# A change to a kernel

A Trainium2 kernel in raw Bass for eight cores. Each change is traced through the code before it is run; then its result is given, and at the end why.

## The reference

~~~python
import math
import jax, jax.numpy as jnp
from jax import lax
import numpy as np
D_MODEL = 1024
BATCH = 8
SEQ = 4096
DEPTH = 2
N_MIXERS = 2
CHUNK = 128
D_FF = 2816
A_WIDTH = 2 * D_MODEL
A_GROUPS = 8
A_GROUP_DIM = A_WIDTH // A_GROUPS
B_HEADS = 4
B_QK_DIM = D_MODEL // B_HEADS
B_V_DIM = 2 * B_QK_DIM
B_V_WIDTH = B_HEADS * B_V_DIM
ROPE_BASE = 10000.0
ALPHA = float((2 * DEPTH) ** 0.25)
BETA = float((8 * DEPTH) ** -0.25)
N_A = (DEPTH + 1) // 2
N_B = DEPTH // 2
LN_EPS = 1e-5
GN_EPS = 1e-6
kernel_name = "deepnorm_macaron_gmlp_retention_hybrid"
def layer_norm(x, g, b):
    xf = x.astype(jnp.float32)
    mu = jnp.mean(xf, axis=-1, keepdims=True)
    var = jnp.mean(jnp.square(xf - mu), axis=-1, keepdims=True)
    y = (xf - mu) * lax.rsqrt(var + LN_EPS)
    return (y * g.astype(jnp.float32) + b.astype(jnp.float32)).astype(x.dtype)
def swiglu(x, w_gate, w_up, w_down):
    return (jax.nn.silu(x @ w_gate) * (x @ w_up)) @ w_down
def chunked_spatial_gating(x, w_in, ln_g, ln_b, w_s, b_s, w_out):
    B, S, _ = x.shape
    nc = S // CHUNK
    z = jax.nn.gelu(x @ w_in, approximate=False)
    u, v = jnp.split(z, 2, axis=-1)
    v = layer_norm(v, ln_g, ln_b)
    v = v.reshape(B, nc, CHUNK, A_GROUPS, A_GROUP_DIM)
    causal = jnp.tril(jnp.ones((CHUNK, CHUNK), dtype=bool))
    w = jnp.where(causal[None], w_s, jnp.zeros((), w_s.dtype)).astype(v.dtype)
    mixed = jnp.einsum('gts,bcsgd->bctgd', w, v)
    mixed = mixed + b_s.T.astype(v.dtype)[None, None, :, :, None]
    gated = u * mixed.reshape(B, S, A_WIDTH)
    return gated @ w_out
def rotary(x, pos):
    half = x.shape[-1] // 2
    inv = ROPE_BASE ** (-jnp.arange(half, dtype=jnp.float32) / half)
    ang = pos.astype(jnp.float32)[:, None] * inv[None, :]
    cos = jnp.cos(ang)[None, :, None, :].astype(x.dtype)
    sin = jnp.sin(ang)[None, :, None, :].astype(x.dtype)
    x1, x2 = x[..., :half], x[..., half:]
    return jnp.concatenate([x1 * cos - x2 * sin, x1 * sin + x2 * cos], axis=-1)
def retention(x, w_in, w_out):
    B, S, _ = x.shape
    nc = S // CHUNK
    proj = x @ w_in
    q, k, v, g = jnp.split(proj, [D_MODEL, 2 * D_MODEL, 2 * D_MODEL + B_V_WIDTH], axis=-1)
    pos = jnp.arange(S)
    q = rotary(q.reshape(B, S, B_HEADS, B_QK_DIM), pos).astype(jnp.float32)
    k = (rotary(k.reshape(B, S, B_HEADS, B_QK_DIM), pos).astype(jnp.float32)
         * (B_QK_DIM ** -0.5))
    v = v.reshape(B, S, B_HEADS, B_V_DIM).astype(jnp.float32)
    log_gamma = jnp.log1p(-jnp.exp2(-5.0 - jnp.arange(B_HEADS, dtype=jnp.float32)))
    idx = jnp.arange(CHUNK, dtype=jnp.float32)
    rel = idx[:, None] - idx[None, :]
    intra_decay = jnp.where(rel >= 0,
                            jnp.exp(log_gamma[:, None, None] * jnp.maximum(rel, 0.0)),
                            0.0)
    query_decay = jnp.exp(log_gamma[:, None] * (idx + 1.0))[None, :, :, None]
    key_decay = jnp.exp(log_gamma[:, None] * (CHUNK - 1.0 - idx))[None, :, :, None]
    chunk_decay = jnp.exp(log_gamma * CHUNK)[None, :, None, None]
    def to_chunks(t):
        return t.reshape(B, nc, CHUNK, B_HEADS, t.shape[-1]).transpose(1, 0, 3, 2, 4)
    def step(state, inp):
        qi, ki, vi = inp
        scores = jnp.einsum('bhtd,bhsd->bhts', qi, ki) * intra_decay[None]
        inner = jnp.einsum('bhts,bhsv->bhtv', scores, vi)
        cross = jnp.einsum('bhtd,bhdv->bhtv', qi, state) * query_decay
        new_state = state * chunk_decay + jnp.einsum('bhsd,bhsv->bhdv', ki * key_decay, vi)
        return new_state, inner + cross
    state0 = jnp.zeros((B, B_HEADS, B_QK_DIM, B_V_DIM), jnp.float32)
    _, y = lax.scan(step, state0, (to_chunks(q), to_chunks(k), to_chunks(v)))
    y = y.transpose(1, 0, 3, 2, 4).reshape(B, S, B_HEADS, B_V_DIM)
    mu = jnp.mean(y, axis=-1, keepdims=True)
    var = jnp.mean(jnp.square(y - mu), axis=-1, keepdims=True)
    y = ((y - mu) * lax.rsqrt(var + GN_EPS)).reshape(B, S, B_V_WIDTH).astype(x.dtype)
    return (jax.nn.silu(g) * y) @ w_out
def setup_inputs(seed: int = 0) -> dict:
    key = jax.random.key(seed)
    ks = jax.random.split(key, 16)
    f32 = jnp.float32
    nrm = lambda k, shape, scale: jax.random.normal(k, shape, f32) * scale
    x = jax.random.normal(ks[0], (BATCH, SEQ, D_MODEL), f32)
    ln_g = 1.0 + nrm(ks[1], (DEPTH, 3, D_MODEL), 0.1)
    ln_b = nrm(ks[2], (DEPTH, 3, D_MODEL), 0.02)
    ffn_w_gate = nrm(ks[3], (DEPTH, 2, D_MODEL, D_FF), D_MODEL ** -0.5)
    ffn_w_up = nrm(ks[4], (DEPTH, 2, D_MODEL, D_FF), D_MODEL ** -0.5)
    ffn_w_down = nrm(ks[5], (DEPTH, 2, D_FF, D_MODEL), BETA * D_FF ** -0.5)
    a_w_in = nrm(ks[6], (N_A, D_MODEL, 2 * A_WIDTH), D_MODEL ** -0.5)
    a_ln_g = 1.0 + nrm(ks[7], (N_A, A_WIDTH), 0.1)
    a_ln_b = nrm(ks[8], (N_A, A_WIDTH), 0.02)
    a_w_s = nrm(ks[9], (N_A, A_GROUPS, CHUNK, CHUNK), CHUNK ** -0.5)
    a_b_s = 1.0 + nrm(ks[10], (N_A, A_GROUPS, CHUNK), 0.1)
    a_w_out = nrm(ks[11], (N_A, A_WIDTH, D_MODEL), BETA * A_WIDTH ** -0.5)
    b_w_in = nrm(ks[12], (N_B, D_MODEL, 2 * D_MODEL + 2 * B_V_WIDTH), D_MODEL ** -0.5)
    b_w_out = nrm(ks[13], (N_B, B_V_WIDTH, D_MODEL), BETA * B_V_WIDTH ** -0.5)
    return {"x": x, "ln_g": ln_g, "ln_b": ln_b,
            "ffn_w_gate": ffn_w_gate, "ffn_w_up": ffn_w_up, "ffn_w_down": ffn_w_down,
            "a_w_in": a_w_in, "a_ln_g": a_ln_g, "a_ln_b": a_ln_b,
            "a_w_s": a_w_s, "a_b_s": a_b_s, "a_w_out": a_w_out,
            "b_w_in": b_w_in, "b_w_out": b_w_out}
def reference(x, ln_g, ln_b, ffn_w_gate, ffn_w_up, ffn_w_down,
              a_w_in, a_ln_g, a_ln_b, a_w_s, a_b_s, a_w_out,
              b_w_in, b_w_out):
    for i in range(DEPTH):
        f = swiglu(x, ffn_w_gate[i, 0], ffn_w_up[i, 0], ffn_w_down[i, 0])
        x = layer_norm(ALPHA * x + 0.5 * f, ln_g[i, 0], ln_b[i, 0])
        j = i // N_MIXERS
        if i % N_MIXERS == 0:
            h = chunked_spatial_gating(x, a_w_in[j], a_ln_g[j], a_ln_b[j],
                                       a_w_s[j], a_b_s[j], a_w_out[j])
        else:
            h = retention(x, b_w_in[j], b_w_out[j])
        x = layer_norm(ALPHA * x + h, ln_g[i, 1], ln_b[i, 1])
        f = swiglu(x, ffn_w_gate[i, 1], ffn_w_up[i, 1], ffn_w_down[i, 1])
        x = layer_norm(ALPHA * x + 0.5 * f, ln_g[i, 2], ln_b[i, 2])
    return x
~~~

## The kernel

This version passes the check below. Parts that the changes do not touch are left out, as marked.

~~~python
import math
from collections import deque
from contextlib import ExitStack
import numpy as np
import concourse.bass as bass
import concourse.mybir as mybir
from concourse.bass_utils import run_bass_kernel_spmd
F32 = mybir.dt.float32
BF16 = mybir.dt.bfloat16
I32 = mybir.dt.int32
AF = mybir.ActivationFunctionType
ALU = mybir.AluOpType
AX = mybir.AxisListType
D = 1024
SEQ = 4096
NB = 8
DFF = 2816
KD = D // 128
KF = DFF // 128
DEPTH = 2
ALPHA = float((2 * DEPTH) ** 0.25)
LN_EPS = 1e-5
GN_EPS = 1e-6
CELL = 256
SLOT_BYTES = 8192
NSLOT = 8
NLOW = 6
NXB = 9
T = 1024
NT = SEQ // T
NC = T // 128
NG = T // 512
GAMMAS = [1.0 - 2.0 ** (-5.0 - h) for h in range(4)]
LOG_GAMMAS = [math.log1p(-(2.0 ** (-5.0 - h))) for h in range(4)]
class Tl:
    def __init__(self, ap, space, c0, c1):
        self.ap = ap
        self.space = space
        self.c0 = c0
        self.c1 = c1
    def cells(self):
        return [(self.space, c) for c in range(self.c0, self.c1)]
class Many:
    def __init__(self, ap, parts):
        self.ap = ap
        self.parts = parts
        self.space = parts[0].space
    def cells(self):
        return [c for p in self.parts for c in p.cells()]
class Eng:
    def __init__(self, prog, name, is_pe=False):
        self.prog = prog
        self.name = name
        self.is_pe = is_pe
        self.q = []
        self.sem = prog.new_sem(name)
        self.cnt = 0
        self.known = {}
class Prog:
    def __init__(self, nc, stack):
# ... lines 61 to 73 left out
        self.arena = stack.enter_context(nc.sbuf_tensor("arena", [128, self.arena_bytes // 4], F32))
        self.sp_off = 0
        self.psum = stack.enter_context(nc.psum_tensor("ps", [128, 8, 512], F32))
    def new_sem(self, name):
        h = self.stack.enter_context(self.nc.semaphore("s%d_%s" % (len(self.sems), name)))
        self.sems.append(h)
        return len(self.sems) - 1
    def alloc(self, nbytes):
        nbytes = (nbytes + CELL - 1) // CELL * CELL
        off = self.sp_off
        self.sp_off += nbytes
        self.hwm = max(getattr(self, "hwm", 0), self.sp_off)
        assert self.sp_off <= self.arena_bytes, "arena overflow %d" % self.sp_off
        return off
    def view(self, off, nelem, dt):
        esz = 4 if dt in (F32, I32) else 2
        nb = nelem * esz
        assert off % 4 == 0 and nb % 4 == 0
        ap = self.arena[:, off // 4:(off + nb) // 4]
        if dt != F32:
            ap = ap.bitcast(dt)
        return Tl(ap, "sb", off // CELL, (off + nb + CELL - 1) // CELL)
    def tile(self, nelem, dt):
        esz = 4 if dt in (F32, I32) else 2
        return self.view(self.alloc(nelem * esz), nelem, dt)
    def sub(self, tl, lo, hi, dt):
        esz = 4 if dt in (F32, I32) else 2
        base = tl.c0 * CELL
        return Tl(tl.ap[:, lo:hi], "sb", (base + lo * esz) // CELL, (base + hi * esz + CELL - 1) // CELL)
    def bank(self, b, lo=0, hi=512):
        return Tl(self.psum[:, b, lo:hi], "ps", b, b + 1)
    def op(self, eng, fn, reads=(), writes=(), signal=True, dma_sem=None):
        deps = {}
        cells = self.cells
        ps_reads = [t for t in reads if t.space == "ps"]
        if ps_reads:
            reads = [t for t in reads if t.space != "ps"]
            writes = list(writes) + ps_reads
        for t in reads:
            for c in t.cells():
                st = cells.get(c)
                if st is not None and st[0] is not None:
                    s, v = st[0]
                    if deps.get(s, 0) < v:
                        deps[s] = v
        for t in writes:
            for c in t.cells():
                st = cells.get(c)
                if st is not None:
                    if st[0] is not None:
                        s, v = st[0]
                        if deps.get(s, 0) < v:
                            deps[s] = v
                    for s, v in st[1].items():
                        if deps.get(s, 0) < v:
                            deps[s] = v
        waits = []
        for s, v in deps.items():
            if eng.is_pe and s in self.pe_sems:
                continue
            if eng.known.get(s, 0) >= v:
                continue
            eng.known[s] = v
            waits.append((s, v))
        if dma_sem is not None:
            self.dma_cnt[dma_sem] = self.dma_cnt.get(dma_sem, 0) + 16
            evt = (dma_sem, self.dma_cnt[dma_sem])
            inc = (dma_sem, 16)
        else:
            evt = (eng.sem, eng.cnt + 1)
            if signal:
                eng.cnt += 1
                inc = (eng.sem, 1)
            else:
                inc = None
        for t in reads:
            for c in t.cells():
                st = cells.get(c)
                if st is None:
                    st = cells[c] = [None, {}]
                if st[1].get(evt[0], 0) < evt[1]:
                    st[1][evt[0]] = evt[1]
        for t in writes:
            for c in t.cells():
                cells[c] = [evt, {}]
        eng.q.append((waits, fn, inc))
        return evt
    def emit(self):
        nc = self.nc
        sems = self.sems
        def run(q):
            def body(e):
                for waits, fn, inc in q:
                    for s, v in waits:
                        e.wait_ge(sems[s], v)
                    ins = fn(e)
                    if inc is not None:
                        ins.then_inc(sems[inc[0]], inc[1])
            return body
# ... lines 173 to 178 left out
class Ring:
    def __init__(self, kern):
        P = kern.P
        self.P = P
        self.slots = kern.slots
        self.sems = [[P.new_sem("slot%d_%d" % (i, j)) for j in range(2)] for i in range(NSLOT)]
        self.free = deque(range(NSLOT))
        self.queue = deque()
        self.live = {}
        self.low_only = False
    def add(self, key, parts, low):
        self.queue.append((key, parts, low))
    def pump(self):
        P = self.P
        while self.queue:
            key, parts, low = self.queue[0]
            s = None
            for cand in self.free:
                if cand < NLOW or not (low or self.low_only):
                    s = cand
                    break
            if s is None:
                return
            self.free.remove(s)
            self.queue.popleft()
            lo = 0
            tls = []
            for j, (src, a, b) in enumerate(parts):
                part = P.sub(self.slots[s], lo, lo + a * b, BF16)
                lo += a * b
                v = part.ap.rearrange("p (a b) -> p a b", b=b)
                tl = Tl(v, "sb", part.c0, part.c1)
                P.op(P.pool, lambda e, v=v, src=src: e.dma_start(out=v, in_=src), writes=[tl], dma_sem=self.sems[s][j])
                tls.append(tl)
            self.live[key] = (s, tls)
    def get(self, key):
        return self.live[key][1]
    def slot_of(self, key):
        return self.live[key][0]
    def release(self, key):
        s, _ = self.live.pop(key)
        self.free.append(s)
        self.pump()
class Kern:
# ... lines 223 to 229 left out
        self.wg = dt("ffn_w_gate", [2, 2, D, DFF], F32, kind="ExternalInput").ap()
# ... lines 231 to 243 left out
    def mm(self, out, lhsT, rhs, start, stop, reads, signal=None, loose=False):
        P = self.P
        if signal is None:
            signal = stop
        o, l, r = out.ap, lhsT, rhs
        kw = {"skip_group_check": True} if loose else {}
        P.op(P.pe, lambda e: e.matmul(o, l, r, start=start, stop=stop, **kw), reads=reads, writes=[out], signal=signal)
    def act_fn(self, out, in_, func, bias=None, scale=None, extra_reads=(), accum=None):
        P = self.P
        kw = {}
        if bias is not None:
            kw["bias"] = bias
        if scale is not None:
            kw["scale"] = scale
        wr = [out]
        if accum is not None:
            kw["accum_out"] = accum.ap
            wr.append(accum)
        o, i = out.ap, in_.ap
        P.op(P.act, lambda e: e.activation(o, i, func, **kw), reads=[in_] + list(extra_reads), writes=wr)
    def tt(self, out, in0, in1, op):
        P = self.P
        o, a, b = out.ap, in0.ap, in1.ap
        P.op(P.dve, lambda e: e.tensor_tensor(o, a, b, op), reads=[in0, in1], writes=[out])
    def ts(self, out, in0, s1, s2, op0, op1=None, extra_reads=()):
        P = self.P
        o, a = out.ap, in0.ap
        if op1 is None:
            P.op(P.dve, lambda e: e.tensor_scalar(o, a, s1, None, op0), reads=[in0] + list(extra_reads), writes=[out])
        else:
            P.op(P.dve, lambda e: e.tensor_scalar(o, a, s1, s2, op0, op1), reads=[in0] + list(extra_reads), writes=[out])
    def stt(self, out, in0, scalar, in1, op0, op1, extra_reads=()):
        P = self.P
        o, a, b = out.ap, in0.ap, in1.ap
        P.op(P.dve, lambda e: e.scalar_tensor_tensor(o, a, scalar, b, op0, op1),
             reads=[in0, in1] + list(extra_reads), writes=[out])
    def dma(self, out, in_, sem, xpose=False):
        P = self.P
        o, i = out.ap, in_.ap
        if xpose:
            P.op(P.sp, lambda e: e.dma_start_transpose(out=o, in_=i), reads=[in_], writes=[out], dma_sem=sem)
        else:
            P.op(P.sp, lambda e: e.dma_start(out=o, in_=i), reads=[in_], writes=[out], dma_sem=sem)
    def dram(self, ap, name, c0=0, c1=1):
        return Tl(ap, "dr_" + name, c0, c1)
    def pair(self, b):
        return Tl(self.P.psum[:, b:b + 2, :], "ps", b, b + 2)
    def with_ap(self, tl, ap):
        return Many(ap, [tl])
    def small(self):
        s = self.smalls[self.small_i % len(self.smalls)]
        self.small_i += 1
        return s
    def rsqrt(self, sm, col, n):
        P = self.P
        def f(i):
            return P.sub(sm, col + i * n, col + (i + 1) * n, F32)
        def fi(i):
            t = f(i)
            return Tl(t.ap.bitcast(I32), "sb", t.c0, t.c1)
        x, y, t, w, r = f(0), f(1), f(2), f(3), f(4)
        k0, k1 = 0.703952253, 2.38924456
        k2 = 3.0 / (k0 * k0)
        k3 = 0.5 * k0 * k0 * k0
        self.ts(fi(1), fi(0), 1, None, ALU.logical_shift_right)
        self.ts(fi(1), fi(1), -1.0, float(0x5F1FFFF9), ALU.mult, ALU.add)
        for (a, b, c) in ((y, w, k1), (w, r, k2)):
            if n == 1:
                self.stt(t, a, a.ap, x, ALU.mult, ALU.mult)
            else:
                self.tt(t, a, a, ALU.mult)
                self.tt(t, t, x, ALU.mult)
            self.stt(b, t, -c, a, ALU.add, ALU.mult)
        self.ts(r, r, k3, None, ALU.mult)
        return r
# ... lines 319 to 341 left out
    def alloc_all(self):
        P = self.P
        self.xbuf = [P.tile(D, F32) for _ in range(NXB)]
        self.xT_all = P.tile(KD * T, BF16)
        self.xT_cell = self.xT_all.c0
        self.Gt = P.tile(D, F32)
        self.Bt = P.tile(D, F32)
        self.xb = [P.tile(D, BF16) for _ in range(2)]
        self.xb_i = 0
        self.a_wsT = P.tile(1024, BF16)
        self.a_bias = P.tile(2048, F32)
        self.a_gcol = P.tile(16, F32)
        self.a_bcol = P.tile(16, F32)
        self.S_off = P.alloc(16384)
        self.S = [P.view(self.S_off + h * 4096, 1024, F32) for h in range(4)]
        self.mask = P.tile(128, F32)
        self.ident = P.tile(128, F32)
        self.ones_f = P.tile(128, F32)
        self.ident16 = P.tile(128, BF16)
        self.vdec = P.tile(16, F32)
        self.epsB = P.tile(16, F32)
        self.inv = P.tile(1, F32)
        self.smalls = [P.tile(64, F32) for _ in range(6)]
# ... lines 365 to 378 left out
        self.gt_i = 0
    def xT(self, k, t0, t1):
        c = self.xT_cell + k * (T * 2 // CELL)
        return Tl(self.xT_all.ap[:, k * T + t0:k * T + t1], "sb", c + t0 * 2 // CELL, c + (t1 * 2 + CELL - 1) // CELL)
    def ws_tiles(self, specs):
        off = self.ws
        out = []
        for n, dt in specs:
            out.append(self.P.view(off, n, dt))
            off += n * (4 if dt == F32 else 2)
            off = (off + CELL - 1) // CELL * CELL
        assert off <= self.ws_end, (off, self.ws_end)
        return out
    def plan_loads(self):
        R = self.ring
# ... lines 394 to 409 left out
        for ti in range(self.ntiles):
# ... lines 411 to 427 left out
    def head(self):
        P = self.P
# ... lines 430 to 452 left out
        self.act_fn(self.inv, self.inv, AF.Exp, scale=-math.log(10000.0) / 128.0)
# ... lines 454 to 464 left out
    def load_x(self, ti, c):
        b = (ti * NC + c) % NXB
        r0 = ti * T + c * 128
        self.dma(self.xbuf[b], self.dram(self.x[r0:r0 + 128, :], "x"), self.xld_sems[b])
    def cast_x(self, c, src):
        xb = self.xb[self.xb_i % 2]
        self.xb_i += 1
        self.act_fn(xb, src, AF.Copy)
        self.xpose_x(c, xb)
    def load_gb(self, si):
        li, part = si // 3, si % 3
        for (dst, src, s) in ((self.Gt, self.ln_g, 0), (self.Bt, self.ln_b, 1)):
            ap = dst.ap.rearrange("p (o f) -> p o f", o=1)
            self.dma(self.with_ap(dst, ap), self.dram(src[li, part:part + 1, :].partition_broadcast(128), "lnp"),
                     self.gb_sems[s])
    def flush_pending(self, n=NC):
        pend, self.pending = self.pending[:n], self.pending[n:]
        for f in pend:
            f()
    def bg_step(self, n=1):
        for _ in range(n):
            if self.bg_ops:
                self.bg_ops.pop(0)()
    def dma_consts(self):
        P = self.P
        wst, bs = self.S[0], self.S[2]
        d3 = wst.ap.rearrange("p (g s) -> p g s", s=128)
        self.dma(self.with_ap(wst, d3), self.dram(self.a_w_s[0].rearrange("g t s -> t g s"), "ws"), P.new_sem("ac"))
        bsrc = self.a_b_s[0:1].rearrange("o g t -> o (g t)").partition_broadcast(128)
        self.dma(self.with_ap(bs, bs.ap.rearrange("p (o f) -> p o f", o=1)), self.dram(bsrc, "bs"), P.new_sem("ac"))
        for dst, src in ((self.a_gcol, self.a_ln_g), (self.a_bcol, self.a_ln_b)):
            d_ap = dst.ap
            s_ap = src[0].rearrange("(c p) -> p c", p=128)
            P.op(P.sp, lambda e, d_ap=d_ap, s_ap=s_ap: e.dma_start(out=d_ap, in_=s_ap, allow_slow_non_contiguous=True),
                 writes=[dst], dma_sem=P.new_sem("ac"))
    def setup_a(self):
        P = self.P
# ... lines 502 to 527 left out
    def rot_bg(self):
        PI = math.pi
        TWO_PI = 2.0 * math.pi
        C1 = 6.28125
        C2 = TWO_PI - C1
        MAGIC = 12582912.0
        a0, a1, a2, pos0 = self.S
        ops = self.bg_ops
        for ti in range(self.ntiles):
# ... lines 537 to 539 left out
            ops.append(lambda: self.ts(a1, a1, -MAGIC, None, ALU.add))
            ops.append(lambda: self.stt(a0, a1, -C1, a0, ALU.mult, ALU.add))
            ops.append(lambda: self.stt(a0, a1, -C2, a0, ALU.mult, ALU.add))
            ops.append(lambda: self.ts(a1, a0, PI, TWO_PI, ALU.is_gt, ALU.mult))
            ops.append(lambda: self.tt(a0, a0, a1, ALU.subtract))
            ops.append(lambda: self.ts(a1, a0, -PI, TWO_PI, ALU.is_lt, ALU.mult))
            ops.append(lambda: self.tt(a0, a0, a1, ALU.add))
            ops.append(lambda: self.ts(a2, a0, PI / 2.0, None, ALU.add))
            ops.append(lambda: self.ts(a1, a2, PI, TWO_PI, ALU.is_gt, ALU.mult))
            ops.append(lambda: self.tt(a2, a2, a1, ALU.subtract))
            def fin(ti=ti):
                self.act_fn(a0, a0, AF.Sin)
                self.act_fn(a2, a2, AF.Sin)
                self.dma(self.dram(self.rot[ti, 0], "rot", 2 * ti, 2 * ti + 1), a2, self.rot_sems[0])
                self.dma(self.dram(self.rot[ti, 1], "rot", 2 * ti + 1, 2 * ti + 2), a0, self.rot_sems[1])
            ops.append(fin)
    def ln_chunk(self, ti, si, c, yb, coef, eps):
        P = self.P
        z = self.xt[c]
        last = si == 5
        z3 = self.with_ap(z, z.ap.rearrange("p (b f) -> p b f", f=512))
        self.stt(z3, z3, coef, yb, ALU.mult, ALU.add)
        def rest():
            sm = self.small()
            for hf in range(2):
                o, i = sm.ap[:, hf * 6:hf * 6 + 6], z.ap[:, hf * 512:(hf + 1) * 512]
                P.op(P.dve, lambda e, o=o, i=i: e.bn_stats(o, i), reads=[z], writes=[sm])
            mv, st = sm.ap[:, 12:14], sm.ap[:, 0:12]
            P.op(P.dve, lambda e: e.bn_aggr(mv, st), reads=[sm], writes=[sm])
            x = P.sub(sm, 16, 17, F32)
            self.ts(x, P.sub(sm, 13, 14, F32), eps, None, ALU.add)
            r = self.rsqrt(sm, 16, 1)
            self.stt(z, z, sm.ap[:, 12:13], self.Gt, ALU.subtract, ALU.mult, extra_reads=[sm])
            self.stt(z, z, r.ap, self.Bt, ALU.mult, ALU.add, extra_reads=[r])
        def fin():
            if last:
                b = (ti * NC + c) % NXB
                r0 = ti * T + c * 128
                self.dma(self.dram(self.out[r0:r0 + 128, :], "out", ti * NC + c, ti * NC + c + 1), z, self.xst_sems[b])
                return
            self.cast_x(c, z)
            if si == 3:
                b = (ti * NC + c) % NXB
                self.dma(self.dram(self.xs[c * 128:(c + 1) * 128, :], "xs", c, c + 1), z, self.xst_sems[b])
        return rest, fin
    def prefetch_xT(self, ti, bufs):
        P = self.P
        for c in range(NC):
            b = c % len(bufs)
            r0 = ti * T + c * 128
            xb = bufs[b]
            P.op(P.pool, lambda e, o=xb.ap, i=self.x[r0:r0 + 128, :]: e.dma_start(out=o, in_=i), writes=[xb],
                 dma_sem=self.x16_sems[b])
            self.xpose_x(c, xb)
    def xpose_x(self, c, xb):
        parts = [self.xT(k, c * 128, (c + 1) * 128) for k in range(KD)]
        ap = self.xT_all.ap.rearrange("p (k t) -> p k t", t=T)[:, :, c * 128:(c + 1) * 128]
        self.dma(Many(ap, parts), xb, self.xp_sems[c], xpose=True)
    def cast_x_pe(self, c, src, bank):
        P = self.P
        xb = self.xb[self.xb_i % 2]
        self.xb_i += 1
        self.act_fn(xb, src, AF.Copy)
        bk = P.bank(bank)
        pb = bk.ap.bitcast(BF16)
        for k in range(KD):
            o, i_ap, idt = pb[:, k * 128:(k + 1) * 128], xb.ap[:, k * 128:(k + 1) * 128], self.ident16
            P.op(P.pe, lambda e, o=o, i_ap=i_ap: e.transpose(o, i_ap, idt.ap), reads=[xb, idt], writes=[bk],
                 signal=(k == KD - 1))
        parts = [self.xT(k, c * 128, (c + 1) * 128) for k in range(KD)]
        ap = self.xT_all.ap.rearrange("p (k t) -> p k t", t=T)[:, :, c * 128:(c + 1) * 128]
        src3 = Many(pb.rearrange("p (k t) -> p k t", t=128), [bk])
        dst = Many(ap, parts)
        P.op(P.dve, lambda e, o=dst.ap, i=src3.ap: e.tensor_copy(o, i), reads=[src3], writes=[dst])
    def down(self, ti, si, keys, nf, lhs, coef, eps, merge, c_list=tuple(range(NC)), pairs=(4, 6)):
        R = self.ring
        tiles = []
        for s, key in enumerate(keys):
            (tl,) = R.get(key)
            for f in range(4 * s, min(4 * s + 4, nf)):
                tiles.append((f, tl, f - 4 * s, key))
        groups = [[c] for c in c_list]
        if merge:
            groups = [[c] for c in c_list[:-2]] + [list(c_list[-2:])]
        for grp in groups:
            order = list(tiles)
            final = c_list[-1] in grp and c_list[-1] == NC - 1
            if len(grp) > 1:
                order.sort(key=lambda t: (R.slot_of(t[3]) >= NLOW, t[0]))
            banks = {c: self.pair(pairs[c % 2] if not (len(grp) > 1 and c == grp[1]) else 0) for c in grp}
            for i, (f, tl, fi, key) in enumerate(order):
                for c in grp:
                    b0 = banks[c].c0
                    for half in range(2):
                        self.mm(self.P.bank(b0 + half), lhs(f, c).ap, tl.ap[:, fi, half * 512:(half + 1) * 512],
                                i == 0, i == len(order) - 1, reads=[tl, lhs(f, c)])
                if final and (i == len(order) - 1 or order[i + 1][3] != key):
                    R.release(key)
            parts = [self.ln_chunk(ti, si, c, banks[c], coef, eps) for c in grp]
            for rest, fin in parts:
                rest()
            for c, (rest, fin) in zip(grp, parts):
                if si == 5:
                    fin()
                    if ti + 1 < self.ntiles:
                        self.load_x(ti + 1, c)
                elif c >= NC - 2:
                    self.pending.append(fin)
                else:
                    fin()
    def ffn(self, ti, li, j, si):
        P = self.P
        R = self.ring
        wst = self.ws_tiles([(T, BF16)] * KF + [(512, F32)] * 2)
        h, sg = wst[:KF], wst[KF:]
# ... lines 655 to 658 left out
        for (i, g) in units:
# ... lines 660 to 667 left out
            for fl in range(nfl):
# ... lines 669 to 676 left out
                self.act_fn(tmp, bg, AF.Silu)
                self.tt(P.sub(h[fc], g * 512, (g + 1) * 512, BF16), tmp, bu, ALU.mult)
                if u == 0 or u == 2:
                    self.flush_pending(1)
                if u == 2 and not (ti == 0 and si == 0):
                    self.load_gb(si)
                if ti == 0 and si == 0 and u == 16:
                    self.setup_a()
                if i >= 2:
                    self.bg_step(2)
                u += 1
            if g == NG - 1:
                for key in keys:
                    R.release(key)
        self.bg_step(1000)
        if si == 5 and ti + 1 < self.ntiles:
            self.prefetch_xT(ti + 1, self.xb + [P.view(t.c0 * CELL, D, BF16) for t in sg])
        self.down(ti, si, [base + ("d", s) for s in range(6)], KF,
                  lambda f, c: P.sub(h[f], c * 128, (c + 1) * 128, BF16), 2.0 * ALPHA, 4.0 * LN_EPS, merge=(si == 0))
    def mixer_a(self, ti, si):
        P = self.P
        R = self.ring
        R.low_only = True
        tl = self.ws_tiles([(2048, BF16)] * NC + [(2048, F32)] * 3 + [(512, F32)] * 4)
        vln, vt, ut, mt = tl[:NC], tl[NC:NC + 3], tl[NC + 3:NC + 5], tl[NC + 5:NC + 7]
        vt.append(P.view(ut[0].c0 * CELL, 2048, F32))
        wv = [R.get((ti, "av", i))[0] for i in range(4)]
        bi = 2
        vsm = {}
        def v_part(c, vg):
            nonlocal bi
            if vg == 0:
                vsm[c] = self.small()
            vtb = vt[c % 4 if c < 7 else 0]
            bk = P.bank(bi % 4)
            bi += 1
# ... lines 713 to 745 left out
        for ug in range(4):
            (wu,) = R.get((ti, "au", ug))
            for g in range(NG):
                for fl in range(4):
# ... lines 750 to 758 left out
                    for c in range(4):
                        self.mm(P.bank(bm.c0, c * 128, (c + 1) * 128), cells[c].ap,
                                self.a_wsT.ap[:, G8 * 128:(G8 + 1) * 128], True, True, reads=[cells[c], self.a_wsT],
                                signal=(c == 3))
                    u_t, m_t = ut[i % 2], mt[i % 2]
                    i += 1
                    self.act_fn(u_t, bu, AF.Gelu)
                    v3 = "p (c t) -> p c t"
                    bias = P.sub(self.a_bias, fc * 128, (fc + 1) * 128, F32)
                    bias4 = self.with_ap(bias, bias.ap.unsqueeze(1).broadcast_to([128, 4, 128]))
                    self.stt(self.with_ap(m_t, m_t.ap.rearrange(v3, t=128)), Many(bm.ap.rearrange(v3, t=128), [bm]),
                             self.a_gcol.ap[:, fc:fc + 1], bias4, ALU.mult, ALU.add, extra_reads=[self.a_gcol])
                    off0 = (vln[g * 4].c0 - vln[0].c0) * (CELL // 2)
                    allv = self.vln_ap(vln)
                    o_ap = allv[:, off0:off0 + 4 * 2048].rearrange("p (c f) -> p c f", f=2048)[:, :, fc * 128:(fc + 1) * 128]
                    self.tt(Many(o_ap, cells), self.with_ap(m_t, m_t.ap.rearrange(v3, t=128)),
                            self.with_ap(u_t, u_t.ap.rearrange(v3, t=128)), ALU.mult)
            R.release((ti, "au", ug))
        self.down(ti, si, [(ti, "ao", s) for s in range(4)], 16,
                  lambda f, c: P.sub(vln[c], f * 128, (f + 1) * 128, BF16), ALPHA, LN_EPS, merge=False)
        R.low_only = False
        R.pump()
    def vln_ap(self, vln):
        off = vln[0].c0 * CELL
        return self.P.view(off, NC * 2048, BF16).ap
    def mixer_b(self, ti, si):
        P = self.P
        R = self.ring
        R.low_only = True
        xo = [b.c0 * CELL for b in self.xt]
        cosT, sinT = P.view(xo[0], T, F32), P.view(xo[1], T, F32)
        qT = [P.view(xo[2 + 2 * p], 1024, BF16) for p in range(2)]
        kT = [P.view(xo[2 + 2 * p] + 2048, 1024, BF16) for p in range(2)]
        vv = [[P.view(xo[3 + 2 * p] + 1024 * c, 512, BF16) for c in range(4)] for p in range(2)]
        kt = [[P.view(xo[6] + 2048 * p + 1024 * hf, 512, BF16) for hf in range(2)] for p in range(2)]
        sct = [P.view(xo[7] + 1024 * p, 512, BF16) for p in range(2)]
        tl = self.ws_tiles([(T, BF16)] * 16 + [(1024, BF16)] * 2 + [(512, F32)] * 12 + [(512, BF16)] * 4)
        gT, Sbf, ta, tb, sg, ys, gk = tl[:16], tl[16:18], tl[18], tl[19], tl[20:25], tl[25:30], tl[30:34]
        gT_all = P.view(gT[0].c0 * CELL, 16 * T, BF16).ap.rearrange("p (f t) -> p f t", t=T)
        self.dma(cosT, self.dram(self.rot[ti, 0], "rot", 2 * ti, 2 * ti + 1), self.rot_sems[0])
        self.dma(sinT, self.dram(self.rot[ti, 1], "rot", 2 * ti + 1, 2 * ti + 2), self.rot_sems[1])
        if ti == 0:
            for h in range(4):
                P.op(P.dve, lambda e, s=self.S[h]: e.memset(s.ap, 0.0), writes=[self.S[h]])
        cnt = {"b": 0, "s": 0, "sg": 0, "ys": 0}
        sgs, yss, stats = {}, {}, {}
        g512 = [GAMMAS[h] ** 512 for h in range(4)]
        def bank():
            cnt["b"] += 1
            return P.bank((cnt["b"] - 1) % 4)
        def state0(u):
            h = u // 2
            self.act_fn(Sbf[cnt["s"] % 2], self.S[h], AF.Copy, scale=float(g512[h]))
        def proj(u):
            h, g, p = u // 2, u % 2, u % 2
            wq, wk = R.get((ti, "bqk", h))
            sl = slice(g * 512, (g + 1) * 512)
            cs, sn = P.sub(cosT, g * 512, (g + 1) * 512, F32), P.sub(sinT, g * 512, (g + 1) * 512, F32)
            for (w, dst) in ((wq, qT[p]), (wk, kT[p])):
                bb = []
                for hf in range(2):
                    bk = bank()
                    for k in range(KD):
                        xk = self.xT(k, g * 512, (g + 1) * 512)
                        self.mm(bk, w.ap[:, k, hf * 128:(hf + 1) * 128], xk.ap, k == 0, k == KD - 1, reads=[w, xk])
                    bb.append(bk)
                    if hf == 0:
                        yield
                d0, d1 = P.sub(dst, 0, 512, BF16), P.sub(dst, 512, 1024, BF16)
                self.tt(ta, bb[0], cs, ALU.mult)
                self.tt(tb, bb[1], sn, ALU.mult)
                self.tt(d0, ta, tb, ALU.subtract)
                self.tt(ta, bb[0], sn, ALU.mult)
                self.tt(tb, bb[1], cs, ALU.mult)
                self.tt(d1, ta, tb, ALU.add)
                if w is wk:
                    if g == 1:
                        R.release((ti, "bqk", h))
                    for hf in range(2):
                        o = kt[p][hf]
                        self.dma(self.with_ap(o, o.ap.rearrange("p (c d) -> p c d", d=128)), (d0, d1)[hf],
                                 self.kt_sems[2 * p + hf], xpose=True)
                yield
            (wv,) = R.get((ti, "bv", h))
            for c in range(4):
                bk = bank()
                for k in range(KD):
                    xk = self.xT(k, g * 512 + c * 128, g * 512 + (c + 1) * 128)
                    self.mm(bk, xk.ap, wv.ap[:, k, :], k == 0, k == KD - 1, reads=[wv, xk])
                self.act_fn(vv[p][c], bk, AF.Identity, scale=self.vdec.ap[:, h * 4 + c:h * 4 + c + 1], extra_reads=[self.vdec])
                if c == 3 and g == 1:
                    R.release((ti, "bv", h))
                yield
            bk = bank()
            for c in range(4):
                for hf in range(2):
                    a = slice(hf * 512 + c * 128, hf * 512 + (c + 1) * 128)
                    self.mm(P.bank(bk.c0, c * 128, (c + 1) * 128), kT[p].ap[:, a], qT[p].ap[:, a], hf == 0, hf == 1,
                            reads=[kT[p], qT[p]], signal=(c == 3 and hf == 1))
            v3 = "p (c t) -> p c t"
            self.tt(self.with_ap(sct[p], sct[p].ap.rearrange(v3, t=128)), Many(bk.ap.rearrange(v3, t=128), [bk]),
                    Many(self.mask.ap.unsqueeze(1).broadcast_to([128, 4, 128]), [self.mask]), ALU.mult)
            yield
        def group_norm(u):
            h, g = u // 2, u % 2
            sm = stats[u]
            def col(i):
                return P.sub(sm, i * 4, i * 4 + 4, F32)
            nm, e2, sq, x = col(0), col(1), col(2), col(4)
            self.ts(nm, nm, -1.0 / 512, None, ALU.mult)
            self.tt(sq, nm, nm, ALU.mult)
            self.tt(x, e2, self.with_ap(self.epsB, self.epsB.ap[:, h * 4:(h + 1) * 4]), ALU.add)
            self.tt(x, x, sq, ALU.subtract)
            r = self.rsqrt(sm, 16, 4)
            for c in range(4):
                y = yss[(u, c)]
                self.stt(y, y, nm.ap[:, c:c + 1], sgs[(u, c)], ALU.add, ALU.mult, extra_reads=[sm])
                self.act_fn(gk[c], y, AF.Identity, scale=r.ap[:, c:c + 1], extra_reads=[r])
                t0 = g * 512 + c * 128
                parts = [P.sub(gT[h * 4 + j], t0, t0 + 128, BF16) for j in range(4)]
                self.dma(Many(gT_all[:, h * 4:(h + 1) * 4, t0:t0 + 128], parts), gk[c],
                         self.gt_sems[self.gt_i % 8], xpose=True)
                self.gt_i += 1
        def loop(u, steps):
            h, g, p = u // 2, u % 2, u % 2
            (wg,) = R.get((ti, "bg", h))
            S = self.S[h]
            sm = stats[u] = self.small()
            for c in range(4):
                bk = bank()
                for k in range(KD):
                    xk = self.xT(k, g * 512 + c * 128, g * 512 + (c + 1) * 128)
                    self.mm(bk, xk.ap, wg.ap[:, k, :], k == 0, k == KD - 1, reads=[wg, xk])
                s_t = sgs[(u, c)] = sg[cnt["sg"] % 5]
                cnt["sg"] += 1
                self.act_fn(s_t, bk, AF.Silu)
                if c == 3 and g == 1:
                    R.release((ti, "bg", h))
                by = P.bank(4 + c % 2)
                cc = slice(c * 128, (c + 1) * 128)
                sb = Sbf[cnt["s"] % 2]
                self.mm(by, sct[p].ap[:, cc], vv[p][c].ap, True, False, reads=[sct[p], vv[p][c]])
                for hf in range(2):
                    self.mm(by, qT[p].ap[:, hf * 512 + c * 128:hf * 512 + (c + 1) * 128],
                            sb.ap[:, hf * 512:(hf + 1) * 512], False, hf == 1, reads=[qT[p], sb])
                for hf in range(2):
                    ko = kt[p][hf]
                    self.mm(P.bank(6 + hf), ko.ap[:, cc], vv[p][c].ap, c == 0, c == 3, reads=[ko, vv[p][c]], signal=True,
                            loose=True)
                cnt["s"] += 1
                pS = self.pair(6)
                S3 = self.with_ap(S, S.ap.rearrange("p (b f) -> p b f", f=512))
                if c < 3:
                    nb = Sbf[cnt["s"] % 2]
                    self.stt(self.with_ap(nb, nb.ap.rearrange("p (b f) -> p b f", f=512)), S3, float(g512[h]), pS,
                             ALU.mult, ALU.add)
                else:
                    self.stt(S3, S3, float(g512[h]), pS, ALU.mult, ALU.add)
                y = yss[(u, c)] = ys[cnt["ys"] % 5]
                cnt["ys"] += 1
                self.act_fn(y, by, AF.Copy, accum=P.sub(sm, c, c + 1, F32))
                self.act_fn(gk[c], by, AF.Square, scale=float(512.0 ** -0.5), accum=P.sub(sm, 4 + c, 5 + c, F32))
                if c == 3 and u < 7:
                    state0(u + 1)
                if c == 3 and u == 7:
                    group_norm(u)
                steps[c]()
            if u < 7:
                group_norm(u)
        def advance(gen, n):
            for _ in range(n):
                next(gen, None)
        def reload(c):
            b = (ti * NC + c) % NXB
            self.dma(self.xt[c], self.dram(self.xs[c * 128:(c + 1) * 128, :], "xs", c, c + 1), self.xld_sems[b])
        def outp(cl, pairs):
            self.down(ti, si, [(ti, "bo", s) for s in range(4)], 16,
                      lambda f, c: P.sub(gT[f], c * 128, (c + 1) * 128, BF16), ALPHA, LN_EPS, merge=False,
                      c_list=cl, pairs=pairs)
        g0 = proj(0)
        advance(g0, 2)
        self.flush_pending()
        self.load_gb(si)
        advance(g0, 100)
        state0(0)
        for u in range(7):
            gen = proj(u + 1)
            loop(u, [lambda n=n, gen=gen: advance(gen, n) for n in (2, 2, 2, 3)])
        for c in range(4):
            reload(c)
        loop(7, [lambda: None] + [lambda c=c: outp((c,), (0, 2)) for c in range(3)])
        for c in range(4, NC):
            reload(c)
        outp((3,), (0, 2))
        outp(tuple(range(4, NC)), (4, 6))
        R.low_only = False
        R.pump()
_CACHE = {}
def kernel(**inputs):
    x = np.ascontiguousarray(inputs["x"], dtype=np.float32)
    if "nc" not in _CACHE:
        k = Kern()
        _CACHE["nc"] = k.build()
# ... lines 962 to 973 left out
~~~

## The check

Each version is built for the chip and then run in the instruction-level simulator with its race detector on. The run must end, and the outputs must be finite and agree with the reference within bounds. A version can fail by a data race, a semaphore race, a deadlock, NaN or inf, wrong values, a read of memory that it has not written, or a refusal by the build. The simulator fills memory that was never written with NaN and refuses most reads of bytes that still belong to an earlier tile.

## Change 1, to the kernel above

~~~diff
--- before.py
+++ after.py
@@ -272,11 +272,16 @@
             P.op(P.dve, lambda e: e.tensor_scalar(o, a, s1, None, op0), reads=[in0] + list(extra_reads), writes=[out])
         else:
             P.op(P.dve, lambda e: e.tensor_scalar(o, a, s1, s2, op0, op1), reads=[in0] + list(extra_reads), writes=[out])
-    def stt(self, out, in0, scalar, in1, op0, op1, extra_reads=()):
+    def stt(self, out, in0, scalar, in1, op0, op1, extra_reads=(), accum=None):
         P = self.P
         o, a, b = out.ap, in0.ap, in1.ap
-        P.op(P.dve, lambda e: e.scalar_tensor_tensor(o, a, scalar, b, op0, op1),
-             reads=[in0, in1] + list(extra_reads), writes=[out])
+        kw = {}
+        wr = [out]
+        if accum is not None:
+            kw["accum_out"] = accum.ap
+            wr.append(accum)
+        P.op(P.dve, lambda e: e.scalar_tensor_tensor(o, a, scalar, b, op0, op1, **kw),
+             reads=[in0, in1] + list(extra_reads), writes=wr)
     def dma(self, out, in_, sem, xpose=False):
         P = self.P
         o, i = out.ap, in_.ap
@@ -553,23 +558,20 @@
                 self.dma(self.dram(self.rot[ti, 0], "rot", 2 * ti, 2 * ti + 1), a2, self.rot_sems[0])
                 self.dma(self.dram(self.rot[ti, 1], "rot", 2 * ti + 1, 2 * ti + 2), a0, self.rot_sems[1])
             ops.append(fin)
-    def ln_chunk(self, ti, si, c, yb, coef, eps):
-        P = self.P
+    def ln_chunk(self, ti, si, c, yb, coef, eps, junk):
         z = self.xt[c]
         last = si == 5
+        sm = self.small()
+        P = self.P
+        nm, sq, x = P.sub(sm, 0, 1, F32), P.sub(sm, 1, 2, F32), P.sub(sm, 16, 17, F32)
         z3 = self.with_ap(z, z.ap.rearrange("p (b f) -> p b f", f=512))
-        self.stt(z3, z3, coef, yb, ALU.mult, ALU.add)
+        self.stt(z3, z3, coef, yb, ALU.mult, ALU.add, accum=nm)
+        self.ts(nm, nm, -1.0 / D, None, ALU.mult)
+        self.act_fn(junk, z, AF.Square, bias=nm.ap, extra_reads=[nm], accum=sq)
         def rest():
-            sm = self.small()
-            for hf in range(2):
-                o, i = sm.ap[:, hf * 6:hf * 6 + 6], z.ap[:, hf * 512:(hf + 1) * 512]
-                P.op(P.dve, lambda e, o=o, i=i: e.bn_stats(o, i), reads=[z], writes=[sm])
-            mv, st = sm.ap[:, 12:14], sm.ap[:, 0:12]
-            P.op(P.dve, lambda e: e.bn_aggr(mv, st), reads=[sm], writes=[sm])
-            x = P.sub(sm, 16, 17, F32)
-            self.ts(x, P.sub(sm, 13, 14, F32), eps, None, ALU.add)
+            self.ts(x, sq, 1.0 / D, eps, ALU.mult, ALU.add)
             r = self.rsqrt(sm, 16, 1)
-            self.stt(z, z, sm.ap[:, 12:13], self.Gt, ALU.subtract, ALU.mult, extra_reads=[sm])
+            self.stt(z, z, nm.ap, self.Gt, ALU.add, ALU.mult, extra_reads=[nm])
             self.stt(z, z, r.ap, self.Bt, ALU.mult, ALU.add, extra_reads=[r])
         def fin():
             if last:
@@ -611,7 +613,7 @@
         src3 = Many(pb.rearrange("p (k t) -> p k t", t=128), [bk])
         dst = Many(ap, parts)
         P.op(P.dve, lambda e, o=dst.ap, i=src3.ap: e.tensor_copy(o, i), reads=[src3], writes=[dst])
-    def down(self, ti, si, keys, nf, lhs, coef, eps, merge, c_list=tuple(range(NC)), pairs=(4, 6)):
+    def down(self, ti, si, keys, nf, lhs, coef, eps, merge, junk, c_list=tuple(range(NC)), pairs=(4, 6), hold=None):
         R = self.ring
         tiles = []
         for s, key in enumerate(keys):
@@ -635,7 +637,10 @@
                                 i == 0, i == len(order) - 1, reads=[tl, lhs(f, c)])
                 if final and (i == len(order) - 1 or order[i + 1][3] != key):
                     R.release(key)
-            parts = [self.ln_chunk(ti, si, c, banks[c], coef, eps) for c in grp]
+            parts = [self.ln_chunk(ti, si, c, banks[c], coef, eps, junk) for c in grp]
+            if hold is not None:
+                hold.extend(parts)
+                continue
             for rest, fin in parts:
                 rest()
             for c, (rest, fin) in zip(grp, parts):
@@ -690,9 +695,10 @@
                     R.release(key)
         self.bg_step(1000)
         if si == 5 and ti + 1 < self.ntiles:
-            self.prefetch_xT(ti + 1, self.xb + [P.view(t.c0 * CELL, D, BF16) for t in sg])
+            self.prefetch_xT(ti + 1, self.xb[:1] + [P.view(t.c0 * CELL, D, BF16) for t in sg])
         self.down(ti, si, [base + ("d", s) for s in range(6)], KF,
-                  lambda f, c: P.sub(h[f], c * 128, (c + 1) * 128, BF16), 2.0 * ALPHA, 4.0 * LN_EPS, merge=(si == 0))
+                  lambda f, c: P.sub(h[f], c * 128, (c + 1) * 128, BF16), 2.0 * ALPHA, 4.0 * LN_EPS, merge=(si == 0),
+                  junk=self.xb[1] if si == 5 else P.view(sg[0].c0 * CELL, D, BF16))
     def mixer_a(self, ti, si):
         P = self.P
         R = self.ring
@@ -775,7 +781,8 @@
                             self.with_ap(u_t, u_t.ap.rearrange(v3, t=128)), ALU.mult)
             R.release((ti, "au", ug))
         self.down(ti, si, [(ti, "ao", s) for s in range(4)], 16,
-                  lambda f, c: P.sub(vln[c], f * 128, (f + 1) * 128, BF16), ALPHA, LN_EPS, merge=False)
+                  lambda f, c: P.sub(vln[c], f * 128, (f + 1) * 128, BF16), ALPHA, LN_EPS, merge=False,
+                  junk=P.view(ut[0].c0 * CELL, D, BF16))
         R.low_only = False
         R.pump()
     def vln_ap(self, vln):
@@ -809,12 +816,36 @@
         def state0(u):
             h = u // 2
             self.act_fn(Sbf[cnt["s"] % 2], self.S[h], AF.Copy, scale=float(g512[h]))
+        def proj_v(u, c):
+            h, g, p = u // 2, u % 2, u % 2
+            (wv,) = R.get((ti, "bv", h))
+            bk = bank()
+            for k in range(KD):
+                xk = self.xT(k, g * 512 + c * 128, g * 512 + (c + 1) * 128)
+                self.mm(bk, xk.ap, wv.ap[:, k, :], k == 0, k == KD - 1, reads=[wv, xk])
+            self.act_fn(vv[p][c], bk, AF.Identity, scale=self.vdec.ap[:, h * 4 + c:h * 4 + c + 1], extra_reads=[self.vdec])
+            if c == 3 and g == 1:
+                R.release((ti, "bv", h))
+        def gate(u, c):
+            h, g = u // 2, u % 2
+            (wg,) = R.get((ti, "bg", h))
+            bk = bank()
+            for k in range(KD):
+                xk = self.xT(k, g * 512 + c * 128, g * 512 + (c + 1) * 128)
+                self.mm(bk, xk.ap, wg.ap[:, k, :], k == 0, k == KD - 1, reads=[wg, xk])
+            s_t = sgs[(u, c)] = sg[cnt["sg"] % 5]
+            cnt["sg"] += 1
+            self.act_fn(s_t, bk, AF.Silu)
+            if c == 3 and g == 1:
+                R.release((ti, "bg", h))
         def proj(u):
             h, g, p = u // 2, u % 2, u % 2
             wq, wk = R.get((ti, "bqk", h))
-            sl = slice(g * 512, (g + 1) * 512)
+            if u == 0:
+                for c in range(4):
+                    proj_v(u, c)
             cs, sn = P.sub(cosT, g * 512, (g + 1) * 512, F32), P.sub(sinT, g * 512, (g + 1) * 512, F32)
-            for (w, dst) in ((wq, qT[p]), (wk, kT[p])):
+            for (w, dst) in (((wk, kT[p]), (wq, qT[p])) if u == 0 else ((wq, qT[p]), (wk, kT[p]))):
                 bb = []
                 for hf in range(2):
                     bk = bank()
@@ -839,16 +870,13 @@
                         self.dma(self.with_ap(o, o.ap.rearrange("p (c d) -> p c d", d=128)), (d0, d1)[hf],
                                  self.kt_sems[2 * p + hf], xpose=True)
                 yield
-            (wv,) = R.get((ti, "bv", h))
-            for c in range(4):
-                bk = bank()
-                for k in range(KD):
-                    xk = self.xT(k, g * 512 + c * 128, g * 512 + (c + 1) * 128)
-                    self.mm(bk, xk.ap, wv.ap[:, k, :], k == 0, k == KD - 1, reads=[wv, xk])
-                self.act_fn(vv[p][c], bk, AF.Identity, scale=self.vdec.ap[:, h * 4 + c:h * 4 + c + 1], extra_reads=[self.vdec])
-                if c == 3 and g == 1:
-                    R.release((ti, "bv", h))
-                yield
+            if u > 0:
+                for c in range(4):
+                    proj_v(u, c)
+                    yield
+            else:
+                for c in range(4):
+                    gate(u, c)
             bk = bank()
             for c in range(4):
                 for hf in range(2):
@@ -870,7 +898,10 @@
             self.tt(x, e2, self.with_ap(self.epsB, self.epsB.ap[:, h * 4:(h + 1) * 4]), ALU.add)
             self.tt(x, x, sq, ALU.subtract)
             r = self.rsqrt(sm, 16, 4)
+            yield
             for c in range(4):
+                if c == 2:
+                    yield
                 y = yss[(u, c)]
                 self.stt(y, y, nm.ap[:, c:c + 1], sgs[(u, c)], ALU.add, ALU.mult, extra_reads=[sm])
                 self.act_fn(gk[c], y, AF.Identity, scale=r.ap[:, c:c + 1], extra_reads=[r])
@@ -881,19 +912,11 @@
                 self.gt_i += 1
         def loop(u, steps):
             h, g, p = u // 2, u % 2, u % 2
-            (wg,) = R.get((ti, "bg", h))
             S = self.S[h]
             sm = stats[u] = self.small()
             for c in range(4):
-                bk = bank()
-                for k in range(KD):
-                    xk = self.xT(k, g * 512 + c * 128, g * 512 + (c + 1) * 128)
-                    self.mm(bk, xk.ap, wg.ap[:, k, :], k == 0, k == KD - 1, reads=[wg, xk])
-                s_t = sgs[(u, c)] = sg[cnt["sg"] % 5]
-                cnt["sg"] += 1
-                self.act_fn(s_t, bk, AF.Silu)
-                if c == 3 and g == 1:
-                    R.release((ti, "bg", h))
+                if u > 0:
+                    gate(u, c)
                 by = P.bank(4 + c % 2)
                 cc = slice(c * 128, (c + 1) * 128)
                 sb = Sbf[cnt["s"] % 2]
@@ -920,36 +943,47 @@
                 self.act_fn(gk[c], by, AF.Square, scale=float(512.0 ** -0.5), accum=P.sub(sm, 4 + c, 5 + c, F32))
                 if c == 3 and u < 7:
                     state0(u + 1)
-                if c == 3 and u == 7:
-                    group_norm(u)
+                if u == 7 and c < 3:
+                    next(norm6, None)
                 steps[c]()
-            if u < 7:
-                group_norm(u)
+            if u < 6:
+                for _ in group_norm(u):
+                    pass
         def advance(gen, n):
             for _ in range(n):
                 next(gen, None)
         def reload(c):
             b = (ti * NC + c) % NXB
             self.dma(self.xt[c], self.dram(self.xs[c * 128:(c + 1) * 128, :], "xs", c, c + 1), self.xld_sems[b])
-        def outp(cl, pairs):
+        def outp(cl, pairs, hold=None):
             self.down(ti, si, [(ti, "bo", s) for s in range(4)], 16,
                       lambda f, c: P.sub(gT[f], c * 128, (c + 1) * 128, BF16), ALPHA, LN_EPS, merge=False,
-                      c_list=cl, pairs=pairs)
+                      junk=P.view(ta.c0 * CELL, D, BF16), c_list=cl, pairs=pairs, hold=hold)
         g0 = proj(0)
-        advance(g0, 2)
+        state0(0)
+        advance(g0, 1)
         self.flush_pending()
         self.load_gb(si)
         advance(g0, 100)
-        state0(0)
         for u in range(7):
             gen = proj(u + 1)
             loop(u, [lambda n=n, gen=gen: advance(gen, n) for n in (2, 2, 2, 3)])
         for c in range(4):
             reload(c)
-        loop(7, [lambda: None] + [lambda c=c: outp((c,), (0, 2)) for c in range(3)])
+        norm6 = group_norm(6)
+        loop(7, [lambda: None] * 4)
         for c in range(4, NC):
             reload(c)
-        outp((3,), (0, 2))
+        hold = []
+        for c in range(2):
+            outp((c,), (0, 2), hold)
+        for _ in group_norm(7):
+            pass
+        for c in range(2, 4):
+            outp((c,), (0, 2), hold)
+        for rest, fin in hold:
+            rest()
+            fin()
         outp(tuple(range(4, NC)), (4, 6))
         R.low_only = False
         R.pump()
~~~

### Trace

1. The hunks in order.
- `stt` gains `accum`, which passes `accum_out` and adds that tile to `writes`.
- `ln_chunk` drops bn_stats/bn_aggr; columns 0, 1 and 16 of a small tile hold the negated mean, the sum of squares and the variance; `junk` takes the Square output.
- `down` gains `junk` and `hold`.
- `ffn` prefetches through `self.xb[:1]` plus two sg views (3 buffers, was 4); junk is `self.xb[1]` or sg[0].
- `mixer_a`: junk is `ut[0]`.
- `mixer_b` splits out `proj_v` and `gate`; unit 0 runs v first, then k, then q, and its gates inside `proj`.
- `group_norm` becomes a generator with two yields.
- `loop` calls `next(norm6, None)` at u=7, c<3, and runs `group_norm` whole only for u<6.
- `outp` passes junk (`ta`) and `hold`; the tail of `mixer_b` is reordered.

2. `stt` operands. In `ln_chunk` in0 is z in SBUF and in1 is the PSUM pair, so there is one PSUM tensor input, which the Trainium skill's PSUM page allows on the Vector engine. The accumulator is SBUF fp32 and is listed in `wr`, so `op` gives its later readers a semaphore wait. That matters because the VectorE page says a same-engine read after write is not safe by queue order. Accumulator support for this particular builder call is not printed; the skill's general account of accumulator outputs does not exclude it.

3. Is the arithmetic right? nm = -(sum)/1024; Square with bias nm sums (z-mean)^2 into sq; x = sq/1024 + eps; then (z+nm)*G and *r+B. This equals the old formula. `rsqrt` uses columns 16 to 20, apart from 0 and 1. All columns share one 256-byte cell, so every access is ordered.

4. Junk. A bf16 row of 1024 is 2048 bytes, the size of a 512-float tile, so sg[0] and `ta` hold it, and `ut[0]` is at least as large as its 512 floats. At si=5, sg[0] is a prefetch buffer, but there junk is `xb[1]`, which `self.xb[:1]` leaves out. The sequence uses b = 0,1,2,0,1,2,0,1. Reuse is ordered by cell events. Closed.

5. Unit 0's new order. Does `gate(0, c)` find its weights? In the old code `loop(0)` fetched "bg" right after `proj(0)`, and nothing is released for g=0, so the key was already live by then with no release in between. `flush_pending` now comes after `advance(g0, 1)`: four `proj_v` calls and the first k half. They write `vv[0]`, inside xt[3]; the pending fins are for chunks 6 and 7, whose rows are xt[6] and xt[7]. `kt`, inside xt[6], is written only on the following advance, after the flush. `proj(0)` reads tokens 0 to 511, while the fins fill 768 to 1023. Closed.

6. `state0(0)` moved earlier: it reads S[0] after the memset (ti=0) or after the last tile's update, and writes Sbf[0]; no other writer of Sbf runs before `loop(0)`. Closed.

7. Small tiles under `hold`. Six rotate. From loop 6 on they are taken by stats[6], stats[7] and the four held chunks, which makes six distinct tiles. `group_norm(7)` runs after two of them, and each `rest` runs before a seventh is taken. Closed.

8. Delayed normalisation of unit 6. Do its `sgs` and `yss` survive? The rings are `sg[cnt["sg"] % 5]` and `ys[cnt["ys"] % 5]`, five tiles each from `tl[20:25]` and `tl[25:30]`, unchanged by the diff. One count is taken per (u, c), in order 4u+c, in both rings.
- (6,0) to (6,3): counts 24 to 27, slots 4, 0, 1, 2.
- (7,0) to (7,3): counts 28 to 31, slots 3, 4, 0, 1.

9. Run loop 7 by hand. `loop(6)` ends without a norm because of `if u < 6:`, and `norm6 = group_norm(6)` does not start its body.
- c=0: the gate writes sg[3] and y goes to ys[3], both free. `next(norm6)` runs nm, e2 and the rsqrt, then stops at the first `yield`. No y has been consumed.
- c=1: `gate(7, 1)` writes sg[4], which is still `sgs[(6, 0)]`; `self.act_fn(y, by, AF.Copy, ...)` writes ys[4], which is still `yss[(6, 0)]`. Only then does `next(norm6)` handle c=0 and c=1, stopping at `if c == 2`.

10. Consequence. For c=0 the norm reads ys[4] and sg[4], now holding unit 7 chunk 1. The in-place `self.stt(y, y, nm.ap[:, c:c + 1], sgs[(u, c)], ...)` combines that y with unit 6's mean and unit 7's gate. The result goes through gk[0] into gT for head 3, tokens 0 to 127. It also leaves ys[4] changed, so `group_norm(7)` later adds its mean to an already gated value and gates it again: head 3, tokens 640 to 767 are wrong too.

11. Could it be a race instead? `op` orders each access in program order: the overwrite waits for prior readers, and the late reader waits for the overwrite. The wrong data are read in a fixed order on every schedule. All values are finite and were written.

12. The other chunks of unit 6: (6,1) in slot 0 is read at the end of c=1, before (7,2) writes it in c=2. (6,2) in slot 1 is read at the end of c=2, before (7,3) writes it in c=3. Slot 2 is not reused. Only slot 4 is lost.

13. Tail. `outp` for chunks 0 and 1 reads tokens 0 to 255 of gT, produced by norm6 and earlier. `group_norm(7)` fills 512 to 1023 before `outp(tuple(range(4, NC)))`. Banks 0 to 3 serve the held pairs and cell events order their reuse. The reloads of xt[4..7] follow the last reads of the aliased tiles, by the same tracking.

14. Size. In each 1024-token tile, two 128-token blocks take a wrong head 3: 512 of the 2048 inputs to the output projection. The retention branch is a sizeable part of the sum before layer norm, so errors of order a tenth of a unit are expected there, well above bf16 rounding. The bounds are not printed, which leaves some doubt.

15. Forecast: the certain fault is the five-deep sg/ys rings overrun by one chunk in loop 7, deterministic and finite, so wrong values. No race, deadlock or refusal was found to come before it in the printed lines.

Verdict before the run: it gives wrong values (chance of passing: 6 in 100).

### Result

The version gave wrong values.

~~~text
output 0 (8, 4096, 1024): relative error 1.004e-01 (under 2e-2 is asked for); farthest at (1, 1, 728): -2.3389217853546143 for 3.910064697265625
~~~

## Trying a fix

Steps 9 and 10 found it: the farthest element, (1, 1, 728), is token 1, inside the first block named there, and 1.004e-01 against 2e-2 is finite damage. Dropping the first `yield` makes the c=0 resume consume slot 4 before `gate(7, 1)`, with no extra tiles.

~~~diff
--- before.py
+++ after.py
@@ -899,5 +899,4 @@
             self.tt(x, x, sq, ALU.subtract)
             r = self.rsqrt(sm, 16, 4)
-            yield
             for c in range(4):
                 if c == 2:
~~~

The first resume now reads slots 4 and 0, and the second reads slots 1 and 2. Unit 7 writes slots 4, 0 and 1 at c=1, 2 and 3, each after its reader. The third resume finds the generator finished and returns None. No space is added, and `gk` reuse stays ordered by cell events. The remaining risk is a second numerical fault, perhaps in the new accumulator, hidden under the first error. Chance of passing: 92 in 100.

The patched version passed the check.

The pass confirms that removing the first `yield` cures the fault; it adds no order beyond the normalisation's program order, and the version was not run on a chip. What it gives up is the separate pause after the statistics: c=0 now takes them and two chunks, and the third `next(norm6, None)` does nothing. Moving the first `yield` to between chunks 0 and 1 of the norm, instead of dropping it, could have kept three resumes busy: slots 4, 0 and 1 would each still be read before unit 7 takes them. Moving the second `yield` alone would not do, because with the first left in place nothing is read from slot 4 before `gate(7, 1)`. A sixth tile in each ring would be another place to mend, if space is found for the two tiles.

## Why change 1 failed

The code decides this case: a value in a ring indexed by `% 5` has to be read before the fifth later turn takes its slot. Before the change `group_norm(6)` finished inside `loop(6)`, before unit 7 took any slot.

`op` orders the late read after the overwrite, so no race arises; a chip would compute the same wrong values (not run).

The trace in hindsight. The forecast was right, by the true cause. Steps 8 to 10 decided it, and step 12 holds for the other chunks. The result settles step 2's doubt over `accum_out` on `scalar_tensor_tensor`: the version built and ran, and the patched version passed with it. It also settles step 14's doubt over the unprinted bounds. Step 14's "order a tenth of a unit" was an estimate for the errors expected there; the farthest element differs by about 6.25. The patched version keeps the new `stt`, the junk tiles and the `hold` path, and no fault showed in them in the simulator.

To carry over. When a consumer is split into a generator that runs beside the next unit's producer, list the ring slot of each pending item and check that a resume consumes it before the producer's next turn on that slot. Dependency tracking by address orders a late read after the overwrite, so no race is reported.
